# A change to a kernel

A Trainium2 kernel in Tile. Each change is traced through the code before it is run; then its result is given, and at the end why.

## The inputs

From the reference program:

~~~python
D_MODEL = 1024
BATCH = 1
SEQ = 512
DEPTH = 2
N_META = 16
N_A = DEPTH // 2
N_B = DEPTH - N_A
N_HEADS = 8
HEAD_DIM = D_MODEL // N_HEADS
D_FF = 2816
CONV_WIDTH = 3
BLOCK = 128
PAD = (-N_META) % BLOCK
LN_EPS = 1e-5
DEEPNORM_ALPHA = (2 * DEPTH) ** 0.25
DEEPNORM_BETA = (8 * DEPTH) ** -0.25
NEG_INF = -1e30
kernel_name = "yoco_shortconv_fox_macaron_deepnorm"
_drawn_inputs = setup_inputs
def setup_inputs(seed: int = 0) -> dict:
    key = jax.random.key(seed)
    ks = jax.random.split(key, 20)
    f32 = jnp.float32
    def nrm(k, shape, scale):
        return jax.random.normal(k, shape, f32) * scale
    d_s = D_MODEL ** -0.5
    f_s = D_FF ** -0.5
    x = nrm(ks[0], (BATCH, SEQ, D_MODEL), 1.0)
    meta = nrm(ks[1], (N_META, D_MODEL), 1.0)
    ffn1_wg = nrm(ks[2], (DEPTH, D_MODEL, D_FF), d_s)
    ffn1_wu = nrm(ks[3], (DEPTH, D_MODEL, D_FF), d_s)
    ffn1_wd = nrm(ks[4], (DEPTH, D_FF, D_MODEL), f_s * DEEPNORM_BETA)
    ffn2_wg = nrm(ks[5], (DEPTH, D_MODEL, D_FF), d_s)
    ffn2_wu = nrm(ks[6], (DEPTH, D_MODEL, D_FF), d_s)
    ffn2_wd = nrm(ks[7], (DEPTH, D_FF, D_MODEL), f_s * DEEPNORM_BETA)
    ln_gain = 1.0 + nrm(ks[8], (DEPTH, 3, D_MODEL), 0.02)
    ln_bias = nrm(ks[9], (DEPTH, 3, D_MODEL), 0.02)
    conv_w_in = nrm(ks[10], (N_A, D_MODEL, 3 * D_MODEL), d_s)
    conv_w = nrm(ks[11], (N_A, CONV_WIDTH, D_MODEL), CONV_WIDTH ** -0.5)
    conv_w_out = nrm(ks[12], (N_A, D_MODEL, D_MODEL), d_s * DEEPNORM_BETA)
    w_k = nrm(ks[13], (D_MODEL, D_MODEL), d_s)
    w_v = nrm(ks[14], (D_MODEL, D_MODEL), d_s * DEEPNORM_BETA)
    w_f = nrm(ks[15], (D_MODEL, N_HEADS), d_s * 0.5)
    kv_w = jnp.concatenate([w_k, w_v, w_f], axis=1)
    f_bias = 3.0 + nrm(ks[16], (N_HEADS,), 0.5)
    attn_w_q = nrm(ks[17], (N_B, D_MODEL, D_MODEL), d_s)
    attn_w_o = nrm(ks[18], (N_B, D_MODEL, D_MODEL), d_s * DEEPNORM_BETA)
    return {"x": x, "meta": meta,
            "ffn1_wg": ffn1_wg, "ffn1_wu": ffn1_wu, "ffn1_wd": ffn1_wd,
            "ffn2_wg": ffn2_wg, "ffn2_wu": ffn2_wu, "ffn2_wd": ffn2_wd,
            "ln_gain": ln_gain, "ln_bias": ln_bias,
            "conv_w_in": conv_w_in, "conv_w": conv_w, "conv_w_out": conv_w_out,
            "kv_w": kv_w, "f_bias": f_bias,
            "attn_w_q": attn_w_q, "attn_w_o": attn_w_o}
def setup_inputs(seed=0):
    import zlib
    import numpy as np
    out = dict(_drawn_inputs(seed))
    spreads = {}
    factors = {'meta': 10.935, 'f_bias': 26.624, 'attn_w_q': 2.986}
    for name, (base, spread) in spreads.items():
        noise = np.random.default_rng([zlib.crc32(name.encode()), seed]).standard_normal(out[name].shape)
        drawn = base * np.exp(spread * noise) if base else spread * noise
        out[name] = __import__('jax').numpy.asarray(drawn.astype(out[name].dtype))
    for name, factor in factors.items():
        out[name] = (out[name] * factor).astype(out[name].dtype)
    return out
~~~

## The kernel

This version passes the check below. Parts that the changes do not touch are left out, as marked.

~~~python
import math
from contextlib import ExitStack
import concourse.bass as bass
import concourse.tile as tile
from concourse import mybir
from concourse.masks import make_identity
from concourse._compat import with_exitstack
F32 = mybir.dt.float32
F32R = mybir.dt.float32r
I32 = mybir.dt.int32
AF = mybir.ActivationFunctionType
ALU = mybir.AluOpType
# ... lines 13 to 15 left out
P = 128
D = 1024
KD = D // P
S = 512
M = 16
T = S + M
FF = 2816
NF = FF // P
H = 8
DEPTH = 2
ALPHA = (2 * DEPTH) ** 0.25
# ... lines 27 to 35 stand in the diff
KH = KD // 2
@with_exitstack
def trunk_kernel(
    ctx: ExitStack,
    tc: tile.TileContext,
    x, meta,
    ffn1_wg, ffn1_wu, ffn1_wd, ffn2_wg, ffn2_wu, ffn2_wd,
    ln_gain, ln_bias, conv_w_in, conv_w, conv_w_out, kv_w, f_bias,
    attn_w_q, attn_w_o, out,
):
    nc = tc.nc
    cpool = ctx.enter_context(tc.tile_pool(name="cpool", bufs=1))
    act = ctx.enter_context(tc.tile_pool(name="act", bufs=1))
    xp = ctx.enter_context(tc.tile_pool(name="xp", bufs=14))
    hid = ctx.enter_context(tc.tile_pool(name="hid", bufs=12))
    rawp = ctx.enter_context(tc.tile_pool(name="rawp", bufs=3))
    wp = ctx.enter_context(tc.tile_pool(name="wp", bufs=5))
    gup = ctx.enter_context(tc.tile_pool(name="gup", bufs=8))
    nrm = ctx.enter_context(tc.tile_pool(name="nrm", bufs=1))
    tiny = ctx.enter_context(tc.tile_pool(name="tiny", bufs=2))
    dram = ctx.enter_context(tc.tile_pool(name="dram", bufs=1, space=DRAM))
    psp = ctx.enter_context(tc.tile_pool(name="psp", bufs=8, space=PSUM))
    def psum(name):
        return psp.tile([P, 512], F32, tag="ps", name=name)
    def htile(name, dtype=F32R):
        return hid.tile([P, T], dtype, tag="h", name=name)
    def gtile(name, n=T, dtype=F32):
        return gup.tile([P, T + 2], dtype, tag="g", name=name)[:, :n]
    def xtile(name, dtype=F32R):
        return xp.tile([P, KH, HW], dtype, tag="x", name=name)
    ident = cpool.tile([P, P], F32, name="ident")
# ... lines 67 to 69 left out
    ones_all = cpool.tile([P, P], F32, name="ones_all")
# ... lines 71 to 77 left out
    vecs = cpool.tile([P, 120], F32, name="vecs")
    fbias = cpool.tile([H, 1], F32, name="fbias")
    cqT = cpool.tile([P, 4, H], F32, name="cqT")
    y = act.tile([P, KD, T], F32, name="y")
    k_dram = dram.tile([H, P, T], F32, name="k_dram")
    v_dram = dram.tile([H, P, 5 * P], F32, name="v_dram")
    c_dram = dram.tile([H, T], F32, name="c_dram")
# ... lines 85 to 94 stand in the diff
            a, b = (t[:, :n].rearrange("p (k n) -> p k n", k=shape[0]) for t in (wh, wl))
        nc.scalar.copy(a, src)
        nc.vector.tensor_tensor(b, src, a.bitcast(F32), ALU.subtract)
        return a, b
    class Weights:
        def __init__(self, w_ap, r0, kn, c0, n):
            self.a, self.r0, self.kn, self.c0, self.n = w_ap, r0, kn, c0, n
            self.raw, self.got = {}, {}
        def load(self, m):
            g = m // 2
            if g not in self.raw:
                raw = rawp.tile([P, KD, 256], F32, tag="raw", name="raw")
                self.raw[g] = raw
                c = self.c0 + g * 256
                nc.sync.dma_start(
                    raw[:, :self.kn, :],
                    self.a[self.r0:self.r0 + self.kn * P, c:c + 256].rearrange("(k p) n -> p k n", p=P))
            return self.raw[g]
        def __call__(self, m):
            if m not in self.got:
                raw = self.load(m)
                g = m - m % 2
                if self.kn <= KH:
                    src = raw[:, :self.kn, :].rearrange("p k (j n) -> p j k n", j=2)
                    wh, wl = split_w(src, (2, self.kn, P))
                    for j in range(2):
                        self.got[g + j] = wh[:, j], wl[:, j]
                else:
                    self.got[m] = split_w(
                        raw[:, :self.kn, (m - g) * P:(m - g + 1) * P], (self.kn, P))
# ... lines 125 to 131 stand in the diff
                raw = raw.rearrange("p (j k) n -> p j k n", j=2)
                self.raws[half] = raw
                for j, a in enumerate(self.aps):
                    nc.sync.dma_start(
                        raw[:, j], a[half * KH * P:(half + 1) * KH * P, :].rearrange(
                            "(k p) n -> p k n", p=P))
            return self.raws[half]
        def part(self, m, half):
            return self.load(half)[:, :, :, m * P:(m + 1) * P]
        def sums(self):
            if "s" in self.got:
                return
            s = wp.tile([P, KD * P], F32, tag="ws", bufs=1, name="s")
            s = s.rearrange("p (j k n) -> p j k n", j=2, k=KH)
            self.got["s"] = s
            a11, a21, a22 = self.part(0, 0), self.part(1, 0), self.part(1, 1)
            nc.vector.tensor_tensor(s, a21, a22, ALU.add)
            nc.vector.tensor_tensor(a21, a11, a21, ALU.add)
            nc.vector.tensor_tensor(a11, a11, s, ALU.add)
        def __call__(self, name):
            if name not in self.got:
                if name[0] == "s":
                    self.sums()
                if name == "s4":
# ... lines 156 to 165 stand in the diff
        waiting.append([n, fn])
    def tick():
        for entry in waiting:
            entry[0] -= 1
        due = [fn for n, fn in waiting if n <= 0]
        waiting[:] = [entry for entry in waiting if entry[0] > 0]
        for fn in due:
# ... lines 173 to 176 left out
    def gemms(jobs, ks, start=True, stop=True, chained=False):
        for k in ks:
            for ps, (wh, wl), (rh, rl) in jobs:
                for j, (a, b) in enumerate(((wl, rh), (wh, rl), (wh, rh))):
                    nc.tensor.matmul(
                        ps, lhsT=a[:, k, :], rhs=b(k),
                        start=start and k == ks[0] and j == 0,
                        stop=stop and k == ks[-1] and j == 2, skip_group_check=chained)
                tick()
    def run(units):
        gemms([job for jobs, _ in units for job in jobs], range(KD))
        for _, finish in units:
            finish()
    def split_x(dst_h, dst_l, src32):
        nc.scalar.copy(dst_h, src32)
        nc.vector.tensor_tensor(dst_l, src32, dst_h.bitcast(F32), ALU.subtract)
    class Plain:
        def __init__(self, layer):
            self.layer = layer
            self.q = {}
        def made(self, h, m):
            w = SPAN[self.layer][h][1]
            yv = cols(y, h, self.layer)
            key = (m // KH, h)
            if key not in self.q:
                self.q[key] = xtile("xh"), xtile("xl")
# ... lines 203 to 208 stand in the diff
                (lambda k, i=i: self.q[k // KH, h][i][:, k % KH, :w]) for i in range(2))
    class Mixed:
        def __init__(self, layer):
# ... lines 212 to 251 stand in the diff
        nc.vector.tensor_scalar(
            r.bitcast(I32), v.bitcast(I32), -0.5, 1597463007.0, ALU.mult, ALU.add)
        nc.vector.tensor_tensor(a, r, r, ALU.mult)
        nc.vector.scalar_tensor_tensor(a, a, -0.1875, v, ALU.mult, ALU.mult)
        nc.vector.scalar_tensor_tensor(r, a, 0.5625, r, ALU.add, ALU.mult)
        nc.vector.scalar_tensor_tensor(a, r, 64.0 / 9, r, ALU.mult, ALU.mult)
        nc.vector.tensor_tensor(v, v, a, ALU.mult)
        nc.vector.scalar_tensor_tensor(a, v, -10.0 / 3, v, ALU.add, ALU.mult)
        nc.vector.scalar_tensor_tensor(r, a, 5.0, r, ALU.add, ALU.mult)
# ... lines 261 to 267 stand in the diff
        def pre(self, h, scale):
            yv = cols(y, h, self.layer)
            w = yv.shape[2]
            first = nrm.tile([P, HW], F32R, tag="first", bufs=1, name="first")[:, :w]
            nc.scalar.copy(first, yv[:, 0, :])
            def shift():
                pc = psum("pc")[:, :w]
                nc.tensor.matmul(pc, lhsT=ones_pre, rhs=first, start=True, stop=True)
                if scale is None:
                    cb = pc.unsqueeze(1).broadcast_to([P, KD, w])
                    nc.vector.tensor_tensor(yv, yv, cb, ALU.subtract)
                else:
                    cb = pc.unsqueeze(1).broadcast_to([P, KD - 1, w])
                    nc.vector.tensor_tensor(yv[:, 0, :], yv[:, 0, :], pc, ALU.subtract)
                    nc.vector.scalar_tensor_tensor(
                        yv[:, 1:, :], yv[:, 1:, :], scale, cb, ALU.mult, ALU.subtract)
                self.s2[h] = self.tmp(h, "s2")
                nc.scalar.activation(self.s2[h], yv[:, 0, :], AF.Square)
                for m in self.early.pop(h, ()):
                    self.add(h, m)
            later(6, shift)
        def add(self, h, m):
            if h not in self.s2:
                self.early.setdefault(h, []).append(m)
                return
# ... lines 293 to 300 stand in the diff
        def post(self, h):
# ... lines 302 to 309 stand in the diff
            r, a = self.tmp(h, "r", 1), self.tmp(h, "a", 1)
            rsqrt(v, r, a)
# ... lines 312 to 318 stand in the diff
                for j in range(m, m + 2):
                    c = self.i * KD + j
                    nc.scalar.activation(
                        yv[:, j, :], yv[:, j, :], AF.Identity,
                        scale=vecs[:, c:c + 1], bias=vecs[:, 48 + c:49 + c])
                self.to.made(h, m)
    def lagged(n, head, layer, group=1, tail=0):
        seq = [[(m, h) for m in range(g, min(g + group, head))]
               for h in range(2) for g in range(0, head, group)]
# ... lines 328 to 333 stand in the diff
        else:
# ... lines 335 to 348 stand in the diff
                nc.vector.tensor_tensor(yv[:, m, :], yv[:, m, :], ps, ALU.add)
            if norm:
                if m == 0:
                    norm.pre(h, scale if first else None)
                else:
                    norm.add(h, m)
                if m == KD - 1:
                    later(LAG[h], lambda h=h: norm.post(h))
    class Unit:
        def __init__(self, quads, xs, outs):
            self.quads, self.xs, self.w = quads, xs, xs.w
            self.outs = outs
            self.t = {}
        def bank(self, name):
            self.t[name] = [psum(f"p{name}{j}")[:, :self.w] for j in range(2)]
        def product(self, bank, left, right, start):
            if start:
                self.bank(bank)
            wh, wl = self.quads(left)
            for j in range(2):
                gemms([(self.t[bank][j], (wh[:, j], wl[:, j]), self.xs[right])], range(KH),
                      start=start, chained=True)
        def out(self, j, m, h):
            if (j, m) not in self.t:
                self.t[j, m] = self.outs[j](m)
# ... lines 374 to 387 stand in the diff
            self.product("b", "s2", "t2", False)
            for j in range(2):
                nc.scalar.copy(self.out(j, 0, 1), self.t["b"][j])
        def p7(self):
            self.product("b", "s3", "t3", False)
# ... lines 393 to 419 stand in the diff
            finish(i, u)
            if after:
# ... lines 422 to 456 stand in the diff
            wts = Weights(wd, f0 * P, fn, 0, KD)
            if last and c == len(CHUNKS) - 1:
                last(wts, fn, operands)
                return
            down(layer, wts, fn, operands, c == 0,
# ... lines 462 to 477 stand in the diff
    nc.gpsimd.dma_start(vr[96:120, :], conv_w[0].rearrange("j (m p) -> (j m) p", p=P))
# ... lines 479 to 506 stand in the diff
    def ztile(d, i, name):
        if i not in d:
            if i < 6:
                d[i] = htile(name)
            else:
                t = xtile(name).rearrange("p k c -> p (k c)")
                d[6], d[7] = t[:, :T], t[:, T:2 * T]
        return d[i]
    def conv_u(i, h):
        o, w = SPAN[0][h]
        pc, pv = (psum(n)[:, :w] for n in ("pcc", "pcv"))
        def finish():
            if h == 0:
                us[i] = gtile("us", T + 2)
                nc.gpsimd.memset(us[i][:, 0:2], 0.0)
            cs = gtile("cs", w)
            nc.scalar.copy(cs, pc)
            nc.vector.tensor_tensor(us[i][:, 2 + o:2 + o + w], cs, pv, ALU.mult)
        xo = xc.operands(h)
        return [(pc, w_in[1](i), xo), (pv, w_in[2](i), xo)], finish
    def conv_b(i, h):
        o, w = SPAN[0][h]
        pb = psum("pcb")[:, :w]
        def finish():
            u = us[i]
            tap = lambda j: vecs[:, 96 + j * KD + i:96 + j * KD + i + 1]
            z = gtile("z", w)
            nc.scalar.mul(z, u[:, o:o + w], tap(0))
            for j in (1, 2):
                nc.vector.scalar_tensor_tensor(
                    z, u[:, o + j:o + j + w], tap(j), z, ALU.mult, ALU.add)
            nc.vector.tensor_tensor(z, z, pb, ALU.mult)
            split_x(ztile(zh, i, "zh")[:, o:o + w], ztile(zl, i, "zl")[:, o:o + w], z)
        return [(pb, w_in[0](i), xc.operands(h))], finish
    for part, i, h in (
            (conv_u, 0, 0), (conv_u, 1, 0), (conv_b, 0, 0), (conv_u, 0, 1), (conv_b, 0, 1),
            (conv_u, 1, 1), (conv_b, 1, 0), (conv_b, 1, 1)):
# ... lines 544 to 553 left out
    xs2 = Mixed(0)
    ffn(0, ffn2_wg[0], ffn2_wu[0], ffn2_wd[0], 2, xs1, xs2)
    def turn_v(head, vT):
        vk, vm = gtile("vk", 4 * P), tiny.tile([M, P], F32, tag="vm", name="vm")
        pt = psum("pvt")
        for t in range(4):
            nc.tensor.transpose(
                out=pt[:, t * P:(t + 1) * P], in_=vT[:, t * P:(t + 1) * P], identity=ident)
        nc.vector.tensor_copy(vk, pt)
        pm = psum("pvm")
        nc.tensor.transpose(out=pm[:M, :P], in_=vT[:, 4 * P:T], identity=ident)
        nc.vector.tensor_copy(vm, pm[:M, :P])
        nc.gpsimd.dma_start(
# ... lines 567 to 579 stand in the diff
            return
        fr = tiny.tile([P, KD, H], F32, tag="fr", bufs=1, name="fr")
        nc.gpsimd.dma_start(fr, kv_w[:, 2 * D:2 * D + H].rearrange("(k p) n -> p k n", p=P))
        fh = wp.tile([P, KD * P], F32R, tag="wh", name="fh").rearrange("p (k n) -> p k n", k=KD)
        fl = wp.tile([P, KD * P], F32R, tag="wl", name="fl").rearrange("p (k n) -> p k n", k=KD)
        nc.gpsimd.memset(fh.bitcast(F32), 0.0)
        nc.gpsimd.memset(fl.bitcast(F32), 0.0)
        fn = wp.tile([P, KD * P], F32R, tag="wh", name="fn").rearrange("p (k n) -> p k n", k=KD)
        fm = wp.tile([P, KD * P], F32R, tag="wl", name="fm").rearrange("p (k n) -> p k n", k=KD)
        nc.gpsimd.memset(fn.bitcast(F32), 0.0)
        nc.gpsimd.memset(fm.bitcast(F32), 0.0)
        nc.vector.tensor_copy(fh[:, :, 0:H], fr)
        nc.vector.tensor_tensor(fl[:, :, 0:H], fr, fh[:, :, 0:H].bitcast(F32), ALU.subtract)
        nc.vector.tensor_scalar(fn[:, :, 0:H], fh[:, :, 0:H].bitcast(F32), -1.0, None, ALU.mult)
        nc.vector.tensor_scalar(fm[:, :, 0:H], fl[:, :, 0:H].bitcast(F32), -1.0, None, ALU.mult)
        z, e, q, q2, acc = (gtile(n)[:H] for n in ("z", "e", "q", "q2", "acc"))
# ... lines 596 to 603 stand in the diff
                gemms([(ps, wt, xs2[name])], range(KH), start=n == 0, stop=n == len(parts) - 1)
            nc.vector.tensor_scalar(z[:, o:o + w], ps[:H, :], fbias, None, ALU.add)
        nc.scalar.activation(e, z, AF.Abs)
        nc.scalar.activation(e, e, AF.Exp, scale=-1.0)
        nc.vector.tensor_scalar(q, e, 2.0, None, ALU.add)
        nc.vector.reciprocal(q, q)
# ... lines 610 to 612 left out
        for n in (15, 13, 11, 9, 7, 5, 3):
            nc.vector.scalar_tensor_tensor(acc, acc, 1.0 / n, q2, ALU.add, ALU.mult)
        nc.vector.scalar_tensor_tensor(acc, acc, 1.0, q, ALU.add, ALU.mult)
        nc.vector.tensor_scalar(z, z, 0.0, None, ALU.min)
        nc.vector.scalar_tensor_tensor(z, acc, -2.0, z, ALU.mult, ALU.add)
        nc.vector.memset(e, 1.0)
        nc.vector.tensor_tensor_scan(c_keep, e, z, 0.0, ALU.mult, ALU.add)
# ... lines 620 to 629 stand in the diff
            nc.tensor.transpose(
                out=pt[:, :H], in_=c_keep[:, M + t * P:M + (t + 1) * P], identity=ident[:H, :H])
            nc.vector.tensor_copy(cqT[:, t, :], pt[:, :H])
    later(20 * KD, turn_c)
    xq = Plain(1)
    ffn(1, ffn1_wg[1], ffn1_wu[1], ffn1_wd[1], 3, xs2, xq)
    opened = {}
    o_w = Weights(attn_w_o[0], 0, KD, 0, KD)
    q_w = Weights(attn_w_q[0], 0, KD, 0, H)
    qs, kts, vts, cks, ss, pTs, oh, ol = ({} for _ in range(8))
    def fetch(head):
        kts[head] = gtile("kt")
        nc.sync.dma_start(kts[head], k_dram[head])
        vt, v4 = gtile("vt", 4 * P), tiny.tile([M, P], F32, tag="v4", bufs=4, name="v4")
        vts[head] = vt, v4
# ... lines 645 to 650 left out
    def project(heads, parts):
        def unit(head, part):
            o, w = SPAN[1][part]
            ps = psum("pq")[:, :w]
            def finish():
                if part == 0:
                    qs[head] = htile("q", F32)
                nc.scalar.mul(qs[head][:, o:o + w], ps, QSCALE)
            return [(ps, q_w(head), xq.operands(part))], finish
        run([unit(head, part) for head in heads for part in parts])
    def scores(head):
# ... lines 662 to 665 left out
        for t in range(4):
            n = M + (t + 1) * P
            s = place[t]
            for a, b in ((0, n),) if n <= 512 else ((0, 272), (272, n)):
                ps = psum("psc")[:, :b - a]
# ... lines 671 to 711 left out
        if head not in d:
# ... lines 713 to 751 left out
    for head in range(3, 7):
# ... lines 753 to 773 left out
    def last(w, kn, operands):
# ... lines 775 to 778 left out
        for h in range(2):
            yv = cols(y, h, 1)
            pt = {}
# ... lines 782 to 792 left out
            def finish(h=h, pt=pt, st=st):
                mv = tiny.tile([P, 2, 2], F32, tag="mv", name="mv")
                for t in range(2):
                    nc.vector.bn_aggr(out=mv[:, t, :], in_=st[:, t, :, :])
                v, r, a = (tiny.tile([P, 2], F32, tag=n, name=n) for n in "vra")
                nc.vector.tensor_scalar(v, mv[:, :, 1], 4 * EPS, None, ALU.add)
                rsqrt(v, r, a)
                for t in range(2):
                    for g in range(2):
                        o = gtile("o", 512)
                        c = slice(g * 512, (g + 1) * 512)
                        nc.vector.scalar_tensor_tensor(
                            o, pt[t, g], mv[:, t, 0:1], gain[:, c], ALU.subtract, ALU.mult)
                        nc.vector.scalar_tensor_tensor(
# ... lines 807 to 815 stand in the diff
        flush()
    ffn(1, ffn2_wg[1], ffn2_wu[1], ffn2_wd[1], 5, xs3, None, last=last)
_INS = [
    "x", "meta", "ffn1_wg", "ffn1_wu", "ffn1_wd", "ffn2_wg", "ffn2_wu", "ffn2_wd",
    "ln_gain", "ln_bias", "conv_w_in", "conv_w", "conv_w_out", "kv_w", "f_bias",
    "attn_w_q", "attn_w_o",
]
_OUTS = [((1, 512, 1024), "float32")]
def kernel(**inputs):
# ... lines 825 to 831 left out
    for name in _INS:
        a = _np.ascontiguousarray(inputs[name])
        arrays[f"in_{name}_dram"] = a
        args.append(nc.dram_tensor(f"in_{name}_dram", a.shape, _mybir.dt.from_np(a.dtype), kind="ExternalInput").ap())
    for i, (shape, dtype) in enumerate(_OUTS):
        dt = _mybir.dt.from_np(_np.dtype(dtype))
        args.append(nc.dram_tensor(f"out_{i}_dram", shape, dt, kind="ExternalOutput").ap())
# ... lines 839 to 841 left out
    got = tuple(r.results[0][f"out_{i}_dram"] for i in range(len(_OUTS)))
    return got[0]
~~~

## The check

Each version is built for the chip and then run in the instruction-level simulator with its race detector on. The run must end, and the outputs must be finite and agree with the reference within bounds. A version can fail by a data race, a semaphore race, a deadlock, NaN or inf, wrong values, a read of memory that it has not written, or a refusal by the build. The simulator fills memory that was never written with NaN and refuses most reads of bytes that still belong to an earlier tile. Tile gives a tile its slot at its first write; tiles of one tag take their slots in the order in which the code first writes them, while other ready work may be reordered; a deadlock over slots is found when the kernel is built. The race detector takes semaphore waits and drains, with what follows from them, as order. Queue order serves between TensorE's matmuls and transposes, except in the row-tile case below; on another engine it does not order a compute instruction's write after an earlier compute instruction's read, whatever the distance. It also counts as data races, when nothing orders them, two engines on one PSUM bank and 32-partition quadrant, reads included; two matmuls from different row tiles of one tiling mode into one bank and quadrant; and two Pool instructions in which different Q7 cores both read or both write the same 16 partitions, the cores being counted from each operand's start partition. A wait on an engine's compute instruction covers its earlier compute instructions. Most reads of SBUF or PSUM bytes last written under another tensor's name are refused, padding included.

## Change 1, to the kernel above

~~~diff
--- before.py
+++ after.py
@@ -27,9 +27,10 @@
 EPS = 1e-5
 NEG = -1e30
 QSCALE = 1.0 / math.sqrt(P)
-CHUNKS = ((0, 6), (6, 6), (12, 6), (18, 4))
+CHUNKS = ((0, 4), (4, 6), (10, 6), (16, 6))
 LEAD = 3
-LAG = (6, 20)
+LAG = (5, 7)
+SOON = 600
 AHEAD = 3
 SPAN = (((0, 264), (264, 264)), ((16, 256), (272, 256), (16, 512)))
 HW = 264
@@ -85,10 +86,13 @@
     def cols(t, h, layer):
         o, w = SPAN[layer][h]
         return t[:, :, o:o + w]
-    def split_w(src, shape):
+    def split_w(src, shape, home=None):
         n = math.prod(shape)
-        wh = wp.tile([P, KD * P], F32R, tag="wh", name="wh")
-        wl = wp.tile([P, KD * P], F32R, tag="wl", name="wl")
+        if home:
+            wh, wl = (home(t).rearrange("p k c -> p (k c)")[:, :KD * P] for t in ("wh", "wl"))
+        else:
+            wh = wp.tile([P, KD * P], F32R, tag="wh", name="wh")
+            wl = wp.tile([P, KD * P], F32R, tag="wl", name="wl")
         if len(shape) == 3:
             a, b = (t[:, :n].rearrange("p (j k n) -> p j k n", j=shape[0], k=shape[1]) for t in (wh, wl))
         else:
@@ -125,7 +129,7 @@
             return self.got[m]
     class Quads:
         def __init__(self, aps):
-            self.aps, self.raws, self.got = aps, {}, {}
+            self.aps, self.raws, self.got, self.home = aps, {}, {}, {}
         def load(self, half):
             if half not in self.raws:
                 raw = rawp.tile([P, KD, 256], F32, tag="raw", name="raw")
@@ -156,10 +160,10 @@
                     a12 = self.part(0, 1)
                     nc.vector.tensor_tensor(a12, a12, self.part(0, 0), ALU.add)
                 src = {"a11": lambda: self.part(0, 0), "a12": lambda: self.part(0, 1),
-                       "a22": lambda: self.part(1, 1), "s1": lambda: self.got["s"],
+                       "a21": lambda: self.part(1, 0), "a22": lambda: self.part(1, 1), "s1": lambda: self.got["s"],
                        "s2": lambda: self.part(0, 0), "s3": lambda: self.part(1, 0),
                        "s4": lambda: self.part(0, 1)}[name]()
-                self.got[name] = split_w(src, (2, KH, P))
+                self.got[name] = split_w(src, (2, KH, P), self.home.get(name))
             return self.got[name]
     waiting = []
     def later(n, fn):
@@ -203,6 +207,8 @@
             a, b = self.q[key]
             k = m % KH
             split_x(a[:, k:k + 2, :w], b[:, k:k + 2, :w], yv[:, m:m + 2, :])
+        def sums(self):
+            pass
         def operands(self, h):
             w = SPAN[self.layer][h][1]
             return tuple(
@@ -212,40 +218,44 @@
             self.layer = layer
             self.w = SPAN[layer][0][1]
             self.q = {}
-            self.done = set()
         def tiles(self, name, k):
+            if name == "b12":
+                for t in ("xh", "xl"):
+                    self.q[name, t, k] = htile(t)[:, :2 * self.w].rearrange("p (k c) -> p k c", k=2)
+                return tuple(self.q[name, t, k] for t in ("xh", "xl"))
             if name not in self.q:
                 self.q[name] = xtile("xh"), xtile("xl")
             return tuple(t[:, k:k + 2, :self.w] for t in self.q[name])
+        def part(self, i, j, k):
+            return cols(y, j, self.layer)[:, i * KH + k:i * KH + k + 2, :]
         def made(self, h, m):
-            yv = [cols(y, i, self.layer) for i in range(2)]
-            b = lambda i, j: yv[j][:, i * KH + m % KH:i * KH + m % KH + 2, :]
-            k = m % KH
-            if h == 0 and m < KH:
-                a, c = self.tiles("n11", k)
-                nc.scalar.mul(a, b(0, 0), -1.0)
-                nc.vector.scalar_tensor_tensor(
-                    c, b(0, 0), -1.0, a.bitcast(F32), ALU.mult, ALU.subtract)
-            elif h == 0:
-                split_x(*self.tiles("b21", k), b(1, 0))
-            self.done.add((h, m))
-            if h == 0 or not {(1, k), (1, k + KH)} <= self.done:
-                return
+            i, k = m // KH, m % KH
+            split_x(*self.tiles(f"b{i + 1}{h + 1}", k), self.part(i, h, k))
+        def sums(self):
+            b = self.part
             w = self.w
-            sub = lambda t, p, q: nc.vector.tensor_tensor(t, p, q, ALU.subtract)
             new = lambda n: gtile(n, 2 * w).rearrange("p (k c) -> p k c", k=2)
-            t1, t3, t2 = new("t1"), new("t3"), new("t2")
-            sub(t1, b(0, 0), b(0, 1))
-            split_x(*self.tiles("t1", k), t1)
-            sub(t3, b(0, 1), b(1, 1))
-            sub(t2, b(0, 0), t3)
-            split_x(*self.tiles("t2", k), t2)
-            split_x(*self.tiles("t3", k), t3)
-            t4 = new("t4")
-            sub(t4, b(1, 0), t2)
-            split_x(*self.tiles("t4", k), t4)
-            split_x(*self.tiles("b22", k), b(1, 1))
+            t = {}
+            for k in range(0, KH, 2):
+                t1 = new("t1")
+                nc.vector.tensor_tensor(t1, b(0, 0, k), b(0, 1, k), ALU.subtract)
+                split_x(*self.tiles("t1", k), t1)
+            for k in range(0, KH, 2):
+                t3, t2 = new("t3"), new("t2")
+                nc.vector.tensor_tensor(t3, b(1, 1, k), b(0, 1, k), ALU.subtract)
+                nc.vector.scalar_tensor_tensor(t2, b(0, 0, k), -1.0, t3, ALU.mult, ALU.subtract)
+                split_x(*self.tiles("t2", k), t2)
+                t[k] = t2, t3
+            for k in range(0, KH, 2):
+                split_x(*self.tiles("t3", k), t[k][1])
+            for k in range(0, KH, 2):
+                t4, t2 = new("t4"), t[k][0]
+                nc.vector.scalar_tensor_tensor(t4, t2, -1.0, b(1, 0, k), ALU.mult, ALU.subtract)
+                split_x(*self.tiles("t4", k), t4)
         def __getitem__(self, name):
+            if name == "b12":
+                return tuple(
+                    (lambda k, t=t: self.q["b12", t, k - k % 2][:, k % 2, :]) for t in ("xh", "xl"))
             a, b = self.q[name]
             return (lambda k: a[:, k, :self.w]), (lambda k: b[:, k, :self.w])
     def rsqrt(v, r, a):
@@ -261,7 +271,7 @@
     class Norm:
         def __init__(self, layer, i, eps, to):
             self.layer, self.i, self.eps, self.to = layer, i, eps, to
-            self.s1, self.s2, self.early = {}, {}, {}
+            self.s1, self.s2, self.sq, self.early = {}, {}, {}, {}
         def tmp(self, h, tag, bufs=2):
             w = SPAN[self.layer][h][1]
             return nrm.tile([P, HW], F32, tag=tag, bufs=bufs, name=tag)[:, :w]
@@ -293,8 +303,11 @@
             yv = cols(y, h, self.layer)
             if m == 1:
                 self.s1[h] = self.tmp(h, "s1")
-            sq = self.tmp(h, "sq", 2)
+            sq = self.tmp(h, "sq", 3)
             nc.scalar.activation(sq, yv[:, m, :], AF.Square)
+            if m == KD - 1:
+                self.sq[h] = sq
+                return
             nc.gpsimd.tensor_tensor(
                 self.s1[h], yv[:, 0, :] if m == 1 else self.s1[h], yv[:, m, :], ALU.add)
             nc.gpsimd.tensor_tensor(self.s2[h], self.s2[h], sq, ALU.add)
@@ -302,8 +315,16 @@
             yv = cols(y, h, self.layer)
             w = yv.shape[2]
             pd, pv = psum("pd")[:, :w], psum("pv")[:, :w]
-            nc.tensor.matmul(pd, lhsT=ones_all, rhs=self.s1[h], start=True, stop=True)
-            nc.tensor.matmul(pv, lhsT=ones_all, rhs=self.s2[h], start=True, stop=True)
+            for ps, parts in ((pd, (yv[:, KD - 1, :], self.s1[h])), (pv, (self.sq[h], self.s2[h]))):
+                for n, t in enumerate(parts):
+                    nc.tensor.matmul(ps, lhsT=ones_all, rhs=t, start=n == 0, stop=n == 1)
+            with tc.high_priority(offset=SOON):
+                self.finish(h, pd, pv)
+            if h == 1:
+                self.to.sums()
+        def finish(self, h, pd, pv):
+            yv = cols(y, h, self.layer)
+            w = yv.shape[2]
             v = self.tmp(h, "v", 1)
             nc.scalar.activation(v, pd, AF.Square)
             nc.vector.scalar_tensor_tensor(v, pv, self.eps, v, ALU.add, ALU.subtract)
@@ -312,7 +333,7 @@
             b = self.tmp(h, "b", 1)
             nc.vector.scalar_tensor_tensor(b, pd, -1.0, r, ALU.mult, ALU.mult)
             rb, bb = (t.unsqueeze(1).broadcast_to([P, 2, w]) for t in (r, b))
-            for m in (0, KH, 2, KH + 2):
+            for m in range(0, KD, 2):
                 ym = yv[:, m:m + 2, :]
                 nc.vector.tensor_tensor(ym, ym, rb, ALU.mult)
                 nc.vector.tensor_tensor(ym, ym, bb, ALU.add)
@@ -328,6 +349,26 @@
         for m in range(head, n):
             seq += [[(m, 0)], [(m, 1)]] if layer == 0 or m >= n - tail else [[(m, 2)]]
         return seq
+    def products(seq, w, kn, operands, opened, layer, first=3):
+        ks = list(range(kn - 2)) + [kn - 1, kn - 2]
+        pss = {}
+        def part(m, h, ks, start):
+            if start:
+                pss[m, h] = psum("pd_")[:, :SPAN[layer][h][1]]
+            gemms([(pss[m, h], w(m), operands(h))], ks, start=start, stop=ks[-1] == kn - 2)
+        if opened:
+            first = 0
+        for m, h in seq[:first]:
+            part(m, h, ks[:-1], True)
+        for n, (m, h) in enumerate(seq):
+            if (m, h) in opened:
+                pss[m, h] = opened[m, h]
+                gemms([(pss[m, h], w(m), operands(h))], [kn - 1], start=False)
+            elif n < first:
+                part(m, h, ks[-1:], False)
+            else:
+                part(m, h, ks, True)
+            yield (m, h), pss.pop((m, h))
     def down(layer, w, kn, operands, first, norm, scale, opened=None):
         if norm:
             seq = [(m, h) for g in (range(LEAD), range(LEAD, KD)) for h in range(2) for m in g]
@@ -335,14 +376,8 @@
             seq = [mh for g in lagged(KD, 0, layer) for mh in g]
         if opened:
             seq = [(0, 1), (0, 0), (1, 1)] + [mh for mh in seq if mh not in ((0, 1), (0, 0), (1, 1))]
-        for m, h in seq:
+        for (m, h), ps in products(seq, w, kn, operands, opened or {}, layer):
             yv = cols(y, h, layer)
-            if opened and (m, h) in opened:
-                ps = opened[m, h]
-                gemms([(ps, w(m), operands(h))], [kn - 1], start=False)
-            else:
-                ps = psum("pd_")[:, :yv.shape[2]]
-                gemms([(ps, w(m), operands(h))], range(kn))
             if first and not (norm and m > 0):
                 nc.vector.scalar_tensor_tensor(yv[:, m, :], yv[:, m, :], scale, ps, ALU.mult, ALU.add)
             else:
@@ -374,14 +409,14 @@
             o, w = h * self.w, self.w
             return self.t[j, m][:, o:o + w]
         def p1(self):
-            self.product("b", "a11", "n11", True)
+            self.product("b", "a11", "b11", True)
             for j in range(2):
                 nc.scalar.copy(self.out(j, 0, 0), self.t["b"][j])
         def p2(self):
             self.product("a", "a12", "b21", True)
             for j in range(2):
                 o = self.out(j, 0, 0)
-                nc.vector.tensor_tensor(o, self.t["a"][j], o, ALU.subtract)
+                nc.vector.tensor_tensor(o, self.t["a"][j], o, ALU.add)
         def p5(self):
             self.product("c", "s1", "t1", True)
         def p6(self):
@@ -393,27 +428,44 @@
             for j in range(2):
                 o = self.out(j, 1, 1)
                 nc.scalar.copy(o, self.t["b"][j])
-                nc.vector.tensor_tensor(o, o, self.t["c"][j], ALU.subtract)
+                nc.vector.scalar_tensor_tensor(
+                    o, o, -1.0, self.t["c"][j], ALU.mult, ALU.subtract)
         def p4(self):
             self.product("b", "a22", "t4", False)
         def p3(self):
             self.product("c", "s4", "b22", False)
             for j in range(2):
                 o = self.out(j, 0, 1)
-                nc.vector.tensor_tensor(o, self.t["c"][j], o, ALU.subtract)
-    def run_units(units, finish, after=None):
-        units[0].p1()
-        units[0].p2()
-        for i, u in enumerate(units):
+                nc.vector.tensor_tensor(o, self.t["c"][j], o, ALU.add)
+    class Direct:
+        def __init__(self, quads, xs):
+            self.quads, self.xs, self.w = quads, xs, xs.w
+            quads.home = {n: xtile for n in ("a11", "a12")}
+        def half(self, h, finish):
+            ps = {(j, m): psum(f"pc{j}{m}")[:, :self.w] for m in range(2) for j in range(2)}
+            for n in range(2):
+                for m in range(2):
+                    wh, wl = self.quads(f"a{m + 1}{n + 1}")
+                    for j in range(2):
+                        gemms([(ps[j, m], (wh[:, j], wl[:, j]), self.xs[f"b{n + 1}{h + 1}"])],
+                              range(KH), start=n == 0, stop=n == 1, chained=True)
+            for m in range(2):
+                finish(m, h, ps[0, m], ps[1, m])
+    def run_units(units, finish, direct=None, after=None):
+        if direct:
+            for h in range(2):
+                units[0].half(h, direct)
+            if after:
+                after(0)
+        i0 = int(direct is not None)
+        units[i0].p1()
+        units[i0].p2()
+        for i, u in list(enumerate(units))[i0:]:
             nxt = units[i + 1] if i + 1 < len(units) else None
-            if i == 0 and nxt:
-                nxt.p1()
             u.p5()
             u.p6()
-            if i == 0 or not nxt:
-                u.p7()
-            else:
-                u.p7()
+            u.p7()
+            if nxt:
                 nxt.p1()
             u.p4()
             u.p3()
@@ -422,35 +474,42 @@
                 after(i)
             if nxt:
                 nxt.p2()
-    def ffn(layer, wg, wu, wd, ln, xs, to, last=None):
+    def ffn(layer, wg, wu, wd, ln, xs, to, last=None, ready=None):
         norm = Norm(layer, ln, 4 * EPS, to) if not last else None
         o0, w = SPAN[xs.layer][0][0], xs.w
         for c, (f0, fn) in enumerate(CHUNKS):
             hh, hl = {}, {}
-            def finish(i, u, hh=hh, hl=hl):
+            def split_h(j, a, src, hh=hh, hl=hl):
+                if j not in hh:
+                    hh[j], hl[j] = htile("hh"), htile("hl")
+                n = src.shape[1]
+                split_x(hh[j][:, o0 + a:o0 + a + n], hl[j][:, o0 + a:o0 + a + n], src)
+            def finish(i, u, split_h=split_h):
                 g = [u.t[0, m] for m in range(2)]
                 v = [u.t[1, m] for m in range(2)]
-                for m in (1, 0):
-                    j = 2 * i + m
-                    hh[j], hl[j] = htile("hh"), htile("hl")
-                    if m == 1:
-                        nc.scalar.activation(g[1][:, :w], u.t["b"][0], AF.Silu)
-                        nc.scalar.activation(g[1][:, w:2 * w], g[1][:, w:2 * w], AF.Silu)
-                        nc.vector.tensor_tensor(g[1][:, :w], g[1][:, :w], u.t["b"][1], ALU.mult)
-                        nc.vector.tensor_tensor(
-                            g[1][:, w:2 * w], g[1][:, w:2 * w], v[1][:, w:2 * w], ALU.mult)
-                    else:
-                        nc.scalar.activation(g[0][:, :2 * w], g[0][:, :2 * w], AF.Silu)
-                        nc.vector.tensor_tensor(
-                            g[0][:, :2 * w], g[0][:, :2 * w], v[0][:, :2 * w], ALU.mult)
-                    split_x(hh[j][:, o0:o0 + 2 * w], hl[j][:, o0:o0 + 2 * w], g[m][:, :2 * w])
+                nc.scalar.activation(g[1][:, :w], u.t["b"][0], AF.Silu, scale=-1.0)
+                nc.scalar.activation(g[1][:, w:2 * w], g[1][:, w:2 * w], AF.Silu)
+                nc.vector.scalar_tensor_tensor(
+                    g[1][:, :w], u.t["b"][1], -1.0, g[1][:, :w], ALU.mult, ALU.mult)
+                nc.vector.tensor_tensor(g[1][:, w:2 * w], g[1][:, w:2 * w], v[1][:, w:2 * w], ALU.mult)
+                split_h(2 * i + 1, 0, g[1][:, :2 * w])
+                nc.scalar.activation(g[0][:, :2 * w], g[0][:, :2 * w], AF.Silu)
+                nc.vector.tensor_tensor(g[0][:, :2 * w], g[0][:, :2 * w], v[0][:, :2 * w], ALU.mult)
+                split_h(2 * i, 0, g[0][:, :2 * w])
+            def direct(m, h, pg, pu, split_h=split_h):
+                sg = gtile("sg", w)
+                nc.scalar.activation(sg, pg, AF.Silu)
+                nc.vector.tensor_tensor(sg, sg, pu, ALU.mult)
+                split_h(m, h * w, sg)
             units = []
             for i in range(fn // 2):
                 c0 = (f0 + 2 * i) * P
-                units.append(Unit(
-                    Quads([a[:, c0:c0 + 256] for a in (wg, wu)]), xs,
-                    [lambda m: gtile("g"), lambda m: gtile("u")]))
-            run_units(units, finish)
+                q = ready if ready and not (c or i) else Quads([a[:, c0:c0 + 256] for a in (wg, wu)])
+                if c or i:
+                    units.append(Unit(q, xs, [lambda m: gtile("g"), lambda m: gtile("u")]))
+                else:
+                    units.append(Direct(q, xs))
+            run_units(units, finish, None if c else direct)
             def operands(h, hh=hh, hl=hl):
                 o, w = SPAN[layer][h]
                 return (lambda k: hh[k][:, o:o + w]), (lambda k: hl[k][:, o:o + w])
@@ -462,16 +521,20 @@
                  norm if c == len(CHUNKS) - 1 else None, 2 * ALPHA)
     ctx.enter_context(tc.manual_schedule(engines={mybir.EngineType.PE}))
     xs0 = Mixed(0)
+    first = Quads([a[0][:, :256] for a in (ffn1_wg, ffn1_wu)])
     half = D // 2
     rows = ((0, P), (P, 120), (248, P), (376, P), (504, 8))
     mt = [htile("mt", F32)[:M, :half] for _ in range(2)]
     for j in range(2):
         nc.sync.dma_start(mt[j], meta[:, j * half:(j + 1) * half])
     xt = []
-    for r0, n in rows:
+    for i, (r0, n) in enumerate(rows):
         xt.append([htile("xt", F32)[:n, :half] for _ in range(2)])
         for j in range(2):
             nc.sync.dma_start(xt[-1][j], x[0, r0:r0 + n, j * half:(j + 1) * half])
+        if i == 1:
+            first.load(0)
+    first.load(1)
     vr = gtile("vr", P)[:120]
     nc.gpsimd.dma_start(vr[0:48, :], ln_gain.rearrange("l i (m p) -> (l i m) p", p=P))
     nc.gpsimd.dma_start(vr[48:96, :], ln_bias.rearrange("l i (m p) -> (l i m) p", p=P))
@@ -479,28 +542,30 @@
     nc.gpsimd.dma_start(fbias, f_bias.unsqueeze(1))
     def turn_x(h):
         c0, w = SPAN[0][h]
-        for m0 in (0, KH, 2, KH + 2):
-            for m in (m0, m0 + 1):
-                ps = psum("pt")
-                parts = [(mt, M)] if h == 0 else []
-                parts += [(xt[i], rows[i][1]) for i in ((0, 1) if h == 0 else (2, 3, 4))]
-                o = 0
-                for src, n in parts:
-                    nc.tensor.transpose(
-                        out=ps[:, o:o + n], in_=src[m // KH][:, (m % KH) * P:(m % KH + 1) * P],
-                        identity=ident[:n, :n])
-                    o += n
-                nc.scalar.copy(y[:, m, c0:c0 + w], ps[:, :w])
-            xs0.made(h, m0)
+        for m in range(KD):
+            ps = psum("pt")
+            parts = [(mt, M)] if h == 0 else []
+            parts += [(xt[i], rows[i][1]) for i in ((0, 1) if h == 0 else (2, 3, 4))]
+            o = 0
+            for src, n in parts:
+                nc.tensor.transpose(
+                    out=ps[:, o:o + n], in_=src[m // KH][:, (m % KH) * P:(m % KH + 1) * P],
+                    identity=ident[:n, :n])
+                o += n
+            nc.scalar.copy(y[:, m, c0:c0 + w], ps[:, :w])
+            if m % 2:
+                xs0.made(h, m - 1)
+        if h == 1:
+            xs0.sums()
     def turn_vecs():
         ps = psum("pvec")
         nc.tensor.transpose(out=ps[:, :120], in_=vr, identity=ident[:120, :120])
         nc.vector.tensor_copy(vecs, ps[:, :120])
     turn_x(0)
-    turn_x(1)
+    later(KD, lambda: turn_x(1))
     later(8 * KD, turn_vecs)
     xc = Plain(0)
-    ffn(0, ffn1_wg[0], ffn1_wu[0], ffn1_wd[0], 0, xs0, xc)
+    ffn(0, ffn1_wg[0], ffn1_wu[0], ffn1_wd[0], 0, xs0, xc, ready=first)
     w_in = [Weights(conv_w_in[0], 0, KD, j * D, KD) for j in range(3)]
     zh, zl = {}, {}
     us = {}
@@ -567,13 +632,24 @@
             v_dram[head, :, 0:4 * P].rearrange("p (t d) -> p t d", d=P),
             vk.rearrange("p (t d) -> p t d", d=P))
         nc.gpsimd.dma_start(v_dram[head, 0:M, 4 * P:5 * P], vm)
+    def kv_store(i, m, kT, vT):
+        head = 2 * i + m
+        nc.gpsimd.dma_start(k_dram[head], kT)
+        later(KD, lambda: turn_v(head, vT))
     def kv_done(i, u):
         for j in range(2):
-            nc.scalar.copy(u.out(j, 1, 0), u.t["b"][j])
+            nc.scalar.mul(u.out(j, 1, 0), u.t["b"][j], -1.0)
         for m in range(2):
-            head = 2 * i + m
-            nc.gpsimd.dma_start(k_dram[head], u.t[0, m])
-            later(KD, lambda head=head, vT=u.t[1, m]: turn_v(head, vT))
+            kv_store(i, m, u.t[0, m], u.t[1, m])
+    kv0 = {}
+    def kv_direct(m, h, *pss):
+        o, w = SPAN[0][h]
+        for j, ps in enumerate(pss):
+            if h == 0:
+                kv0[j, m] = htile("kvT", F32)
+            nc.scalar.copy(kv0[j, m][:, o:o + w], ps)
+        if h == 1:
+            kv_store(0, m, kv0[0, m], kv0[1, m])
     c_keep = nrm.tile([H, T], F32, name="c_keep")
     def gates(i):
         if i != 1:
@@ -596,8 +672,8 @@
         low = lambda a, b: (a[:, :KH], b[:, :KH])
         high = lambda a, b: (a[:, KH:], b[:, KH:])
         for h, parts in enumerate((
-                ((low(fn, fm), "n11"), (high(fh, fl), "b21")),
-                ((low(fh, fl), "t3"), (low(fh, fl), "b22"), (high(fh, fl), "b22")))):
+                ((low(fh, fl), "b11"), (high(fh, fl), "b21")),
+                ((low(fn, fm), "t3"), (low(fh, fl), "b22"), (high(fh, fl), "b22")))):
             o, w = SPAN[0][h]
             ps = psum("pf")[:, :w]
             for n, (wt, name) in enumerate(parts):
@@ -620,10 +696,11 @@
         nc.gpsimd.dma_start(c_dram, c_keep)
     kv_units = []
     for i in range(H // 2):
+        q = Quads([kv_w[:, j * D + i * 256:j * D + (i + 1) * 256] for j in range(2)])
         kv_units.append(Unit(
-            Quads([kv_w[:, j * D + i * 256:j * D + (i + 1) * 256] for j in range(2)]), xs2,
-            [lambda m: htile("kT", F32), lambda m: htile("vT", F32)]))
-    run_units(kv_units, kv_done, gates)
+            q, xs2, [lambda m: htile("kT", F32), lambda m: htile("vT", F32)])
+            if i else Direct(q, xs2))
+    run_units(kv_units, kv_done, kv_direct, gates)
     def turn_c():
         for t in range(4):
             pt = psum("pct")
@@ -807,9 +884,8 @@
                             o, o, r[:, t:t + 1], bias[:, c], ALU.mult, ALU.add)
                         r0 = (2 * h + t) * P
                         nc.sync.dma_start(out[0, r0:r0 + P, c], o)
-            for m in range(KD):
-                ps = psum("pd_")[:, :yv.shape[2]]
-                gemms([(ps, w(m), operands(h))], range(kn))
+            for (m, _), ps in products(
+                    [(m, h) for m in range(KD)], w, kn, operands, {}, 1, 0 if h else 3):
                 nc.vector.tensor_tensor(yv[:, m, :], yv[:, m, :], ps, ALU.add)
                 later(4 + kn * max(0, 3 - m) * h, lambda m=m, turn=turn: turn(m))
             later(KD // 2, finish)
~~~

### Trace

1. The hunks in order.
 - Constants: `CHUNKS` becomes 4, 6, 6, 6; `LAG` becomes (5, 7); `SOON` is new.
 - `split_w` gains `home`, so a split may live in pool `xp`, tag "x". `Quads` gains `home` and "a21".
 - `Plain.sums` is empty. `Mixed` gets b11, b21, b22, t1 to t4 in `xp`, b12 in `hid`, and its own `sums`.
 - `Norm`: "sq" has 3 buffers, the last row goes through the matmul, `finish` is split off, and `post(1)` calls `to.sums()`.
 - `products` opens three PSUM groups early in `down` and `last`.
 - `Unit`: signs change. `Direct` is new, with four banks per half. `run_units` is reordered.
 - `ffn`, `turn_x`, k/v and gates follow; `turn_x(1)` now waits in `later(KD, ...)`.

2. Signs. t3 is now B22 - B12 and t2 is -(B11) - t3 = B12 - B11 - B22, both negated against before. t4 = -t2 - B21 is negated too. b11 replaces the negated n11, so bank b is the positive A11·B11 and then accumulates negated terms only if the old n11 product was negative. Old b = -A11·B11 + s2·t2; new b = A11·B11 - s2·t2, the old one negated. `finish` uses `scale=-1.0` and `-1.0` on b, and `kv_done` uses `scalar.mul(..., -1.0)`. In `p2`, out = A11·B11 + A12·B21. Gates use fh on b11 and fn on t3. The signs are consistent.

3. `products` k order. For kn = 4, `ks` is [0, 1, 3, 2]; `ks[:-1]` ends at 3, so `stop` is false, and `ks[-1:]` ends at 2, so it is true. Every k is used once, and `start` is set only at k = 0. The opened groups get only kn-1, as before. The groups sit in separate PSUM tiles, so no `first_mm` clears another's bits. This closes.

4. `Norm` sums. s1 covers rows 0 to 6 and s2 rows 0 to 6; `post` adds `yv[:, KD - 1, :]` and `self.sq[h]` by a second matmul into the same bank. sq of row 7 is written in `add(h, 7)` before `later(LAG[h], ...)`. Three buffers leave two for the other half, and `post(0)` depends on nothing later. This closes.

5. Is the shift of `pre` still ahead of the adds it must precede? With `first` and a norm, row 0 is scaled in `down`, and rows 1 to 7 are scaled by `shift`, queued by `later(6, shift)`. Formerly (1, 0) ran 8 ticks before its add, so the shift came at tick 6. Now the first three groups are already open up to `ks[:-1]`. After (0, 0) is yielded, `part(m, h, ks[-1:], False)` gives one tick, then row 1 is added; one more tick, then row 2. The shift arrives at tick 6, inside (0, 1), and multiplies rows 1 and 2, ps included, by the scale. For a call with norm, `first` true and no `opened`, rows 1 and 2 of half 0 come out wrong. The conv call is among lines left out, so which call passes those arguments is not shown, but only a call with norm and `first` true gives `pre` a scale other than None. This is a suspected value fault, kept open.

6. Slots of tag "x". `xp` has `bufs=14` and no hunk raises it. `Mixed.tiles` takes one pair per name: b11, b21, b22, t1, t2, t3, t4, which is 14 tiles. b12 uses `htile`. `Direct` adds `quads.home = {n: xtile for n in ("a11", "a12")}`, and `home(t)` is called for "wh" and "wl", so four more tiles: 18 in total over the stretch. Are early ones released before the late ones are needed?

7. Order of first writes in the first ffn, where every line is printed.
 - `turn_x(0)` runs at once: `made(0, m)` writes b11 and b21, 4 tiles.
 - `later(KD, lambda: turn_x(1))` queues with 8; `turn_vecs` with 64.
 - `ffn` enters `run_units`, and `half(0)` starts with n = 0, m = 0: `self.quads("a11")` splits into home tiles, now 6.
 - Each `gemms` call has one job and `range(KH)`, so 4 ticks. For a11, j = 0 and 1 give ticks 1 to 8. At tick 8 `turn_x(1)` is due.
 - `turn_x(1)` writes b12 (in `hid`) and b22: 8 tiles. It then calls `xs0.sums()`: t1 makes 10, t2 makes 12, t3 makes 14, t4 needs 15 and 16.
 - After this comes a21 (ticks 9 to 16, tag "wh"), and only at n = 1 `self.quads("a12")`, tiles 17 and 18.

8. Can anything be released before t4 or a12 is written? Last readers on the PE queue:
 - a11: `half(1)`, n = 0, since `got` caches the split.
 - b11: `p1` of the later units. b21: `p2`. b22: `half(1)`, n = 1, and `p3`.
 - t1: `p5`. t2: `p6`. t3: `p7`. All belong to units after both halves.

 So no one of the first 14 tiles is free until the PE is past the end of `half(0)`. The second part of `half(0)`, n = 1, reads a12 as its weights. The PE order is fixed by `tc.manual_schedule(engines={mybir.EngineType.PE})`, and the Trainium skill gives matmuls as starting and completing in program order.

9. Could another order of allocation rescue it? Tiles of one tag are first written in code order, so t3 takes slots 13 and 14 before a12. a12 then waits for a slot, the slot waits for a PE read in `half(1)`, and `half(1)` waits for a12 in `half(0)`. A cycle. No earlier owner of "x" is held back or freed here: xs0 is the first user of the pool. Even letting a12 precede t4 gives no slot.

10. Later ffns repeat it. `post(1)` is due 7 ticks after the last row, inside the a11 products, and calls `made(1, ...)` and `sums()` before a12 as well. The k/v pass has the same `Direct`.

11. Other places. `Direct` holds four banks per half, but only two are written when `turn_x(1)` comes; the transposes of `turn_x(1)` rotate through the other six, and their copies to y depend on nothing later, so PSUM closes. The home view `[:, :KD * P]` is 1024 of KH·HW = 1056 columns, in bounds. The split writes land on ACT and DVE under their own tile names, all before the matmuls that read them.

12. Weighing. The value fault of step 5 would show only in a finished run. The slot cycle of steps 7 to 9 is present in the first ffn on every schedule, with all deciding lines printed, and a slot deadlock is found at the build. The forecast is a deadlock over tag "x".

Verdict before the run: it deadlocks (chance of passing: 4 in 100).

### Result

The version deadlocked.

~~~text
DeadlockException: Deadlock detected!
Tile raw_778 (needed by I-779, InstDMACopy from kernel.py::113) is waiting for a slot of tag 'raw' (without tag= or offset=, a tile's tag is its name) of pool 'rawp' (bufs=3); all of that tag's slots are held by raw_137, raw_536, raw_573.
Tile xh_315 (needed by I-317, InstTensorCopy from kernel.py::195) is waiting for a slot of tag 'x' of pool 'xp' (bufs=14); all of that tag's slots are held by wh_201, wl_202, xh_155, xh_181, xh_267, xh_285, xh_297, xh_307, xl_156, xl_182, xl_268, xl_286, xl_298, xl_308.
Tile wh_640 (needed by I-642, InstTensorCopy from kernel.py::100) is waiting for a slot of tag 'wh' (without tag= or offset=, a tile's tag is its name) of pool 'wp' (bufs=5); all of that tag's slots are held by wh_323, wh_379, wh_539, wh_576, wh_612.
If the tiles on a line above must be live at the same time, raise bufs= for their tag or give some of them another tag.
  line 915, in kernel: with _tile.TileContext(nc) as tc:
~~~

## Trying a fix

Steps 6 to 9 found it: xh_315 is t4; wh_201 and wl_202 are a11; the twelve xh/xl holders are b11, b21, b22, t1, t2, t3. A12 must precede t3. `ffn(1)` reuses full xs2, so its `Direct` cannot take "x". Step 5's early adds are closed too.

~~~diff
--- before.py
+++ after.py
@@ -377,5 +377,6 @@
         if opened:
             seq = [(0, 1), (0, 0), (1, 1)] + [mh for mh in seq if mh not in ((0, 1), (0, 0), (1, 1))]
-        for (m, h), ps in products(seq, w, kn, operands, opened or {}, layer):
+        for (m, h), ps in products(
+                seq, w, kn, operands, opened or {}, layer, 0 if first and norm else 3):
             yv = cols(y, h, layer)
             if first and not (norm and m > 0):
@@ -441,6 +442,9 @@
         def __init__(self, quads, xs):
             self.quads, self.xs, self.w = quads, xs, xs.w
-            quads.home = {n: xtile for n in ("a11", "a12")}
+            if "t1" not in xs.q:
+                quads.home = {n: xtile for n in ("a11", "a12")}
         def half(self, h, finish):
+            for name in self.quads.home:
+                self.quads(name)
             ps = {(j, m): psum(f"pc{j}{m}")[:, :self.w] for m in range(2) for j in range(2)}
             for n in range(2):
~~~

With both splits first, b11, b21, a11, a12, b22, t1 and t2 fill 14 slots; t3 and t4 inherit those of a11 and a12 after `half(1)`, which needs neither. Six waiting t2, t3 and t4 temporaries, with `vr`, leave one "g" slot for `sg`, just enough. The xs2 reuse falls back to "wh", four of five. A norm that scales keeps whole products before its adds. Left-out attention lines remain the main risk. Chance of passing: 70 in 100.

The patched version deadlocked.

~~~text
DeadlockException: Deadlock detected!
Tile wh_21005 (needed by I-21007, InstTensorCopy from kernel.py::100) is waiting for a slot of tag 'wh' (without tag= or offset=, a tile's tag is its name) of pool 'wp' (bufs=5); all of that tag's slots are held by wh_20869, wh_20889, wh_20911, wh_20943, wh_20977.
If the tiles on a line above must be live at the same time, raise bufs= for their tag or give some of them another tag.
  line 919, in kernel: with _tile.TileContext(nc) as tc:
~~~

### A second try, on top of the first

The first tag is cured: no "x" line remains, and a second fault shows. All five held tiles and the sixth, wh_21005, bear the weight tag "wh". The spacing fits `last`: `products` splits m = 0 to 2 early, then m = 3, 4 and 5. Both halves call the same `w`, and `got` keeps every split until `h` = 1. Formerly the last chunk had 4 rows, so `self.kn <= KH` made one split serve two m, four tiles in all. `CHUNKS` now ends with 6 rows: one split per m, eight tiles for five slots, and m = 5 waits for a read in the second half. The second half has to make its own splits; clearing `got` alone would keep four raw tiles for three slots, so `raw` is cleared too and reloaded.

~~~diff
--- before.py
+++ after.py
@@ -860,4 +860,7 @@
         for h in range(2):
             yv = cols(y, h, 1)
+            if h:
+                w.got.clear()
+                w.raw.clear()
             pt = {}
             st = tiny.tile([P, 2, 2, 6], F32, tag="st", name="st")
~~~

In the first half three early splits are live at most, and each frees its slot after its own products; the second half reads fresh splits of the same weights, one at a time. Raw tiles are freed once both of their columns are split. `CHUNKS` stays. The message names no other tag, so earlier parts likely schedule. What remains is a race or a value that only the run can show, for instance in left-out lines. Chance of passing: 73 in 100.

The patched version passed the check.

The pass confirms that both slot cycles are gone; it was not run on a chip. The patch gives up the early groups in a call whose norm scales, keeps the a11 and a12 splits of the `xs2` call in "wh", and loads and splits the weights of the last chunk twice; ending `CHUNKS` with 4 again is another remedy for the second cycle, not run. Of the six "g" temporaries that the first try counted as waiting, the two of t2 need not be held: their split has its slots, and the writes of t4 that read them need no slot of "x". "A12 must precede t3" holds only while a12 stays in "x". No run tested the `xs2` or step 5 hunk alone; the latter rests on a left-out call.

## Why change 1 failed

The deciding rule, first writes in code order within a tag, comes from the check's text; with the fixed PE order, a tile that the PE needs must not be queued behind one whose slot only that PE work, or PE work after it, can release. Before the change the splits of a11 and a12 lived in `wp`, so the 14 tiles of a `Mixed` filled `xp` exactly.

The second fault has a plainer rule: with the fixed PE order, splits kept for a second pass must all fit their tag at once. `Weights.got` keeps them across both halves of `last`. The old `CHUNKS` ended with 4, where one split serves two columns, so all of them fitted into `wp`. Moving the short chunk to the front took that protection away, and the first deadlock hid it.

On a chip. The build stops while the instructions are being ordered, so no program exists and nothing reaches a chip.

The trace in hindsight. Steps 7 to 9 decided the first deadlock, and their count holds. The trace did not count the weight splits of `last` for a six-row chunk, so the second deadlock went unforeseen.

Step 10 is false in "Later ffns repeat it": in the call on `xs2` no `post(1)` falls inside the a11 products. All 14 of its tiles are already live from the k/v pass, so a11 itself would be the fifteenth.

Step 5 rested on a left-out call, as it said. Its ordering stands: rows 1 and 2 of half 0 are added one and two ticks after `pre`, the shift comes at six. No result settles whether values came out wrong: the first two builds stopped, and the patched version opens no groups early in such a call.

To carry over. When weight tiles move into a full tag, or a chunk size changes how many splits stay cached, count the live tiles in first-write order, and check that what frees the next slot does not stand, in the fixed PE order, behind a matmul that needs the tile waiting for that slot or one queued later in that tag.
